# A change to a kernel

A Trainium2 kernel in raw Bass. Each change is traced through the code before it is run; then its result is given, and at the end why.

## The inputs

From the reference program:

~~~python
D_MODEL = 1024
BATCH = 1
SEQ = 256
DEPTH = 2
HEAD_DIM = 64
MOBA_HEADS = 8
SWA_HEADS = 8
SWA_KV_HEADS = 2
MOBA_WIDTH = MOBA_HEADS * HEAD_DIM
SWA_WIDTH = SWA_HEADS * HEAD_DIM
SWA_KV_WIDTH = SWA_KV_HEADS * HEAD_DIM
MIX_WIDTH = MOBA_WIDTH + SWA_WIDTH
IN_WIDTH = 3 * MOBA_WIDTH + SWA_WIDTH + 2 * SWA_KV_WIDTH
MOBA_BLOCK = 256
MOBA_TOPK = 3
MOBA_Q_CHUNK = 32
SWA_WINDOW = 128
D_FF = -(-8 * D_MODEL // (3 * 256)) * 256
ROPE_THETA = 10000.0
EPS = 1e-6
NEG_INF = -1e30
SPLIT_OFFSETS = [MOBA_WIDTH, 2 * MOBA_WIDTH, 3 * MOBA_WIDTH,
                 3 * MOBA_WIDTH + SWA_WIDTH, 3 * MOBA_WIDTH + SWA_WIDTH + SWA_KV_WIDTH]
kernel_name = "hymba_moba_swa_sink_sandwich_trunk"
_drawn_inputs = setup_inputs
def setup_inputs(seed: int = 0) -> dict:
    key = jax.random.key(seed)
    ks = jax.random.split(key, 16)
    f32 = jnp.float32
    def nrm(k, shape, scale):
        return jax.random.normal(k, shape, f32) * scale
    def gain(k, width):
        return 1.0 + 0.05 * jax.random.normal(k, (DEPTH, width), f32)
    return {
        "x": jax.random.normal(ks[0], (BATCH, SEQ, D_MODEL), f32),
        "w_in": nrm(ks[1], (DEPTH, D_MODEL, IN_WIDTH), D_MODEL ** -0.5),
        "b_in": nrm(ks[2], (DEPTH, IN_WIDTH), 0.02),
        "w_out": nrm(ks[3], (DEPTH, MIX_WIDTH, D_MODEL), MIX_WIDTH ** -0.5),
        "g_attn_pre": gain(ks[4], D_MODEL),
        "g_attn_post": gain(ks[5], D_MODEL),
        "g_moba_out": gain(ks[6], MOBA_WIDTH),
        "g_swa_out": gain(ks[7], SWA_WIDTH),
        "attn_sinks": nrm(ks[8], (DEPTH, SWA_HEADS), 0.5),
        "g_ffn_pre": gain(ks[9], D_MODEL),
        "g_ffn_post": gain(ks[10], D_MODEL),
        "w_gate": nrm(ks[11], (DEPTH, D_MODEL, D_FF), D_MODEL ** -0.5),
        "w_up": nrm(ks[12], (DEPTH, D_MODEL, D_FF), D_MODEL ** -0.5),
        "w_down": nrm(ks[13], (DEPTH, D_FF, D_MODEL), D_FF ** -0.5),
    }
def setup_inputs(seed=0):
    import zlib
    import numpy as np
    out = dict(_drawn_inputs(seed))
    spreads = {}
    factors = {'attn_sinks': 3.348}
    for name, (base, spread) in spreads.items():
        noise = np.random.default_rng([zlib.crc32(name.encode()), seed]).standard_normal(out[name].shape)
        drawn = base * np.exp(spread * noise) if base else spread * noise
        out[name] = __import__('jax').numpy.asarray(drawn.astype(out[name].dtype))
    for name, factor in factors.items():
        out[name] = (out[name] * factor).astype(out[name].dtype)
    return out
~~~

## The kernel

This version passes the check below. Parts that the changes do not touch are left out, as marked.

~~~python
from contextlib import ExitStack
import concourse.bass as bass
from concourse import mybir
F32 = mybir.dt.float32
F32R = mybir.dt.float32r
BF16 = mybir.dt.bfloat16
ACT = mybir.ActivationFunctionType
ALU = mybir.AluOpType
AX = mybir.AxisListType
P = 128
D = 1024
T = 2
SEQ = P * T
HEAD = 64
HEADS = 8
GROUP = HEADS * HEAD
KV = 2 * HEAD
IN = 4 * GROUP + 2 * KV
FF = 2816
BANK = 512
SCALE = HEAD ** -0.5
EPS = 1e-6
NEG = -1e30
MOBA, SWA = 0, 1
BLOCK = 2048
BLOCKS = [("in", 0, 8, 3 * GROUP + GROUP, 256)]
for col in (3 * GROUP, GROUP, 0, 2 * GROUP):
    BLOCKS += [("in", k, 4, col, BANK) for k in (0, 4)]
FIRST_OUT = len(BLOCKS)
BLOCKS += [("out", k, 4, col, BANK) for k in (4, 0) for col in (0, BANK)]
FIRST_FFN = len(BLOCKS)
FFN_CHUNKS = -(-FF // BANK)
# ... lines 33 to 35 left out
FIRST_DOWN = len(BLOCKS)
KF = FF // P
KF_OWN = 20
BLOCKS += [("down", k, 2, 0, D) for k in range(0, KF, 2)]
NB = len(BLOCKS)
PROJ_COLS = [(4 * GROUP, 256), (3 * GROUP, BANK), (GROUP, BANK), (0, BANK), (2 * GROUP, BANK)]
RAW = 3
SLOTS = 4
SKIP_AT = 38
def slot(b, slots=SLOTS):
    return b % slots if b < SKIP_AT else (b - NB) % slots
def before(b, slots=SLOTS):
    c = b - 1
    while slot(c % NB, slots) != slot(b, slots):
        c -= 1
    return c
def freed_by(b):
    needs = [max(before(x) for x in range(c + 1)) for c in range(NB)]
    return [c for c in range(NB) if needs[c] == b]
def completes(b, t):
    m, k0, nk, col, n = BLOCKS[b]
    if m == "down":
        return [("down", t, c) for c in range(2)] if k0 + nk == KF else []
    if m == "out":
        return [("out", t, col // BANK)] if k0 == 0 else []
    if k0 + nk < D // P:
        return []
    return [("proj", (b + 1) // 2, t)] if m == "in" else [(m, col // BANK, t)]
ROUNDS = [(0, (0, 1, 2, 3)), (1, (0, 1)), (1, (2, 3))]
class Order:
    def __init__(self, names):
        self.names = list(names)
        self.at = {n: i for i, n in enumerate(self.names)}
        self.n = len(self.names)
        self.said = 0
    def tick(self, name):
        assert self.names[self.said % self.n] == name, (self.names[self.said % self.n], name)
        self.said += 1
    def before(self, L, name):
        return L * self.n + self.at[name]
    def done(self, L, name):
        return L * self.n + self.at[name] + 1
HOLDS = [[] for _ in range(8)]
# ... lines 79 to 103 left out
BANK_OF = {name: b for b in range(8) for name in HOLDS[b]}
def trunk(nc, x_in, w_in, b_in, w_out, g_attn_pre, g_attn_post, g_moba, g_swa, sinks_in,
          g_ffn_pre, g_ffn_post, w_gate, w_up, w_down, cos_in, sin_in, out):
    depth = w_in.shape[0]
    weights = {"in": w_in, "out": w_out, "gate": w_gate, "up": w_up, "down": w_down}
    with ExitStack() as ctx:
        def sb(name, shape, dt=F32):
            return ctx.enter_context(nc.sbuf_tensor(name, shape, dt))
        def sem(name):
            return ctx.enter_context(nc.semaphore(name))
# ... lines 114 to 121 left out
        gain_b = sb("gain_b", [P, D])
# ... lines 123 to 130 left out
        silu = [work[:, 6 + t, :] for t in range(T)]
# ... lines 132 to 146 left out
        ss_y, rstd_y = norms[:, 4:8].rearrange("p (t c) -> p t c", t=T), norms[:, 8:10]
        ss_o, rstd_o = norms[:, 10:12], norms[:, 12:14]
        constants = sb("constants", [P, 2])
        minus_half, eps = constants[:, 0:1], constants[:, 1:2]
        junk = [[silu[t].bitcast(BF16) for t in range(T)], [rope_tmp.bitcast(BF16)] * T]
        bank = [ctx.enter_context(nc.psum_tensor(f"bank{b}", [P, BANK], F32)) for b in range(8)]
# ... lines 153 to 160 left out
        places_free = sem("places_free")
        out_done = sem("out_done")
        const_ready = sem("const_ready")
        hi_ready = sem("hi_ready")
        lo_ready = sem("lo_ready")
        block_used = sem("block_used")
        full = [sem(f"full{b}") for b in range(8)]
        drained = [sem(f"drained{b}") for b in range(8)]
        hiT_ready = sem("hiT_ready")
        x_ready = sem("x_ready")
        rows_ready = sem("rows_ready")
        squares_x = sem("squares_x")
        rstd_x_ready = sem("rstd_x_ready")
        squares_y = sem("squares_y")
        rstd_y_ready = sem("rstd_y_ready")
        rotated = sem("rotated")
        max_ready = sem("max_ready")
        sink_arg_ready = sem("sink_arg_ready")
        sink_exp_ready = sem("sink_exp_ready")
        probsT_used = sem("probsT_used")
        o_ready = sem("o_ready")
        rstd_o_ready = sem("rstd_o_ready")
        o_scaled = sem("o_scaled")
        eps_added = sem("eps_added")
        pool_step = sem("pool_step")
        dve_step = sem("dve_step")
        HELD = [Order(names) for names in HOLDS]
        RAW_IN = [Order([b for b in range(NB) if slot(b, RAW) == n]) for n in range(RAW)]
        USED = Order([b for b in range(NB) if not completes(b, T - 1)])
        tiles = [(ph, t) for ph in range(2) for t in range(T)]
        X_READY, ROWS, SQ_X, R_X, R_Y = (Order(tiles) for _ in range(5))
        SQ_Y = Order([(ph, t, c) for ph, t in tiles for c in range(2)])
        groups = [(SWA, 0), (SWA, 1), (MOBA, 0), (MOBA, 1)]
        O_READY, R_O, O_SCALED = (Order(groups) for _ in range(3))
        ROTATED = Order([(0, 0), (1, 0), (0, 1), (1, 1), (2, 0), (2, 1), (3, 0), (3, 1)])
        rounds = [(g, r) for g in (SWA, MOBA) for r in range(3)]
        MAX = Order(rounds)
        PV = Order([(g, r, j) for g, r in rounds for j in range(2) if r == 1 or j == 0])
        SINK_ARG, SINK_EXP = Order([0, 1]), Order([0, 1])
        HIT = Order([("ht", 0, 0, 0), ("ht", 0, 0, 1), ("ht", 0, 1, 0), ("ht", 0, 1, 1), ("mix", SWA, 0),
                     ("mix", SWA, 1), ("mix", MOBA, 0), ("mix", MOBA, 1), ("ht", 1, 0, 0), ("ht", 1, 0, 1),
                     ("ht", 1, 1, 0), ("ht", 1, 1, 1)] + [("ft", c, t) for c in range(FFN_CHUNKS) for t in range(T)])
        def transposed(name):
            if name[0] == "ht":
                return actT, 4 * name[3], 4, name[2]
            if name[0] == "mix":
                return actT, 4 * name[1], 4, name[2]
            if 4 * name[1] < KF_OWN:
                return fT, 4 * name[1], 4, name[2]
            return actT, 4 * name[1] - KF_OWN, KF - 4 * name[1], name[2]
        def tokens(t):
            return slice(t * P, (t + 1) * P)
        def broadcast(row, width):
            return row.rearrange("(a n) -> a n", a=1).broadcast_to([P, width])
        block = ctx.enter_context(nc.Block())
        @block.sync
        def _(sp):
            def place_free(sem, count):
                sp.wait_ge(sem, count)
                sp.sem_inc(places_free, 1)
            def load_block(L, b, wait=True):
                m, k, nk, col, n = BLOCKS[b]
                r = slot(b, RAW)
                if wait:
                    place_free(lo_ready, L * NB + before(b, RAW) + 1)
                sp.dma_start(raw[:, r, :].rearrange("p (k n) -> p k n", k=nk),
                             weights[m][L, k * P:(k + nk) * P, col:col + n].rearrange("(k p) n -> p k n", p=P)
                             ).then_inc(raw_in[r], 16)
            def load_bias(L, ci):
                col, n = PROJ_COLS[ci]
                sp.dma_start(bias[:, ci % 2, 0:n], broadcast(b_in[L, col:col + n], n)).then_inc(bias_in[ci % 2], 16)
            def load_sinks(L):
                sp.dma_start(sinks[:].rearrange("p j i -> p (j i)"), broadcast(sinks_in[L], HEADS)
                             ).then_inc(sinks_loaded, 16)
            def projected(L, ci, t):
                name = ("proj", ci, t)
                place_free(drained[BANK_OF[name]], HELD[BANK_OF[name]].done(L, name) + 1)
            sp.dma_start(x[:, 0, :], x_in[0, 0:P, :]).then_inc(x_in_done[0], 16)
            sp.dma_start(gain_a[:], broadcast(g_attn_pre[0], D)).then_inc(gain_a_in, 16)
            load_block(0, 0, wait=False)
            load_block(0, 1, wait=False)
            load_block(0, 2, wait=False)
            load_bias(0, 0)
            sp.dma_start(x[:, 1, :], x_in[0, P:SEQ, :]).then_inc(x_in_done[1], 16)
            load_block(0, 3)
            sp.dma_start(cos[:], cos_in.rearrange("(t p) n -> p t n", p=P)).then_inc(tables_in, 16)
            sp.dma_start(sin[:], sin_in.rearrange("(t p) n -> p t n", p=P)).then_inc(tables_in, 16)
            load_sinks(0)
            load_bias(0, 1)
            for L in range(depth):
                for b in range(RAW + 1, NB):
                    load_block(L, b)
                    if b == 6:
                        place_free(rows_ready, ROWS.done(L, (0, 1)))
                        sp.dma_start(gain_a[:, 0:GROUP], broadcast(g_moba[L], GROUP)).then_inc(gain_a_in, 16)
                        sp.dma_start(gain_a[:, GROUP:D], broadcast(g_swa[L], GROUP)).then_inc(gain_a_in, 16)
                        sp.dma_start(gain_b[:], broadcast(g_attn_post[L], D)).then_inc(gain_b_in, 16)
                    if b == 7:
                        projected(L, 0, 1)
# ... lines 260 to 266 left out
                    if b == 15:
                        projected(L, 4, 1)
                        sp.dma_start(gain_ffn, broadcast(g_ffn_pre[L], D)).then_inc(gain_ffn_in, 16)
                    if b == 24:
                        place_free(x_ready, X_READY.done(L, (0, 1)))
                        sp.dma_start(gain_b[:], broadcast(g_ffn_post[L], D)).then_inc(gain_b_in, 16)
                if L < depth - 1:
                    following = L + 1
                    place_free(rows_ready, ROWS.done(L, (1, 1)))
                    sp.dma_start(gain_a[:], broadcast(g_attn_pre[following], D)).then_inc(gain_a_in, 16)
                    load_bias(following, 0)
                    load_bias(following, 1)
                    load_sinks(following)
                    for b in range(RAW + 1):
                        load_block(following, b)
            for t in range(T):
                sp.wait_ge(x_ready, X_READY.done(depth - 1, (1, t)))
                sp.dma_start(out[0, tokens(t), :], x[:, t, :]).then_inc(out_done, 16)
            sp.wait_ge(out_done, 16 * T)
        @block.gpsimd
        def _(pool):
            for b in range(8):
                pool.sem_inc(drained[b], 1)
            pool.sem_inc(block_used, USED.n)
            nc.gpsimd.memset(ident[:], 0.0).then_inc(const_ready, 1)
            nc.gpsimd.memset(masks[:], 0.0).then_inc(const_ready, 1)
            nc.gpsimd.memset(minus_half, -0.5).then_inc(const_ready, 1)
            nc.gpsimd.memset(eps, EPS).then_inc(const_ready, 1)
            pool.wait_ge(const_ready, 4)
            nc.gpsimd.affine_select(out=ident[:], in_=ident[:], compare_op=ALU.not_equal, fill=1.0, base=0,
                                    pattern=[[-1, P]], channel_multiplier=1).then_inc(const_ready, 1)
            for n in (1, 3):
                nc.gpsimd.affine_select(out=masks[:, n, :], in_=masks[:, n, :], compare_op=ALU.is_ge, fill=NEG,
                                        base=0, pattern=[[-1, P]], channel_multiplier=1).then_inc(const_ready, 1)
            nc.gpsimd.affine_select(out=masks[:, 2, :], in_=masks[:, 2, :], compare_op=ALU.is_gt, fill=NEG,
                                    base=0, pattern=[[1, P]], channel_multiplier=-1).then_inc(const_ready, 1)
            PER_LAYER = 20
            n_step = [0]
            def link(L, ins):
                n_step[0] += 1
                ins.then_inc(pool_step, 1)
                pool.wait_ge(pool_step, n_step[0])
            def rotate(L, ci, t):
                if ci == 0:
                    src = stage[t][:, 0:KV].rearrange("p (j i d) -> p j i d", j=2, i=1)
                    dst = roped[t][:, 0:KV].rearrange("p (i j d) -> p j i d", j=2, i=1)
                else:
                    src = stage[t].rearrange("p (j i d) -> p j i d", j=2, i=4)
                    dst = roped[t].rearrange("p (i j d) -> p j i d", j=2, i=4)
# ... lines 316 to 321 left out
                x1, x2 = src[:, :, :, 0:half], src[:, :, :, half:HEAD]
                pool.wait_ge(drained[BANK_OF["proj", ci, t]],
                             HELD[BANK_OF["proj", ci, t]].done(L, ("proj", ci, t)) + 1)
                if ci:
                    b = BANK_OF["qk", ci - 1, t]
                    pool.wait_ge(full[b], HELD[b].done(L, ("qk", ci - 1, t)))
                if (ci, t) != ROTATED.names[0]:
                    pool.wait_ge(rotated, ROTATED.before(L, (ci, t)))
                nc.gpsimd.tensor_tensor(dst[:, :, :, 0:half], x1, c, ALU.mult)
                nc.gpsimd.tensor_tensor(tmp[0], x2, s, ALU.mult)
                nc.gpsimd.tensor_tensor(dst[:, :, :, half:HEAD], x2, c, ALU.mult)
                link(L, nc.gpsimd.tensor_tensor(tmp[1], x1, s, ALU.mult))
                nc.gpsimd.tensor_tensor(dst[:, :, :, 0:half], dst[:, :, :, 0:half], tmp[0], ALU.subtract)
                nc.gpsimd.tensor_tensor(dst[:, :, :, half:HEAD], dst[:, :, :, half:HEAD], tmp[1], ALU.add
                                        ).then_inc(rotated, 1)
                ROTATED.tick((ci, t))
            def rms_x(L, ph, t):
                pool.wait_ge(squares_x, SQ_X.done(L, (ph, t)))
                nc.gpsimd.tensor_tensor(ss_x[:, t:t + 1], ss_x[:, t:t + 1], eps, ALU.add).then_inc(eps_added, 1)
                pool.wait_ge(eps_added, R_X.done(L, (ph, t)))
                nc.gpsimd.tensor_tensor(rstd_x[:, t:t + 1], ss_x[:, t:t + 1], minus_half, ALU.pow
                                        ).then_inc(rstd_x_ready, 1)
                R_X.tick((ph, t))
            def rms_y(L, ph, t):
                pool.wait_ge(squares_y, SQ_Y.done(L, (ph, t, 0)))
                link(L, nc.gpsimd.tensor_tensor(ss_y[:, t, 0:1], ss_y[:, t, 0:1], eps, ALU.add))
                pool.wait_ge(squares_y, SQ_Y.done(L, (ph, t, 1)))
                link(L, nc.gpsimd.tensor_tensor(ss_y[:, t, 0:1], ss_y[:, t, 0:1], ss_y[:, t, 1:2], ALU.add))
                nc.gpsimd.tensor_tensor(rstd_y[:, t:t + 1], ss_y[:, t, 0:1], minus_half, ALU.pow
                                        ).then_inc(rstd_y_ready, 1)
                R_Y.tick((ph, t))
            def rms_o(L, g, t):
                b = BANK_OF["pv", g, t]
                pool.wait_ge(drained[b], HELD[b].done(L, ("pv", g, t)) + 1)
                link(L, nc.gpsimd.tensor_tensor(ss_o[:, t:t + 1], ss_o[:, t:t + 1], eps, ALU.add))
                nc.gpsimd.tensor_tensor(rstd_o[:, t:t + 1], ss_o[:, t:t + 1], minus_half, ALU.pow
                                        ).then_inc(rstd_o_ready, 1)
                R_O.tick((g, t))
            pool.wait_ge(const_ready, 8)
            rms_x(0, 0, 0)
            pool.wait_ge(tables_in, 32)
            rms_x(0, 0, 1)
            for L in range(depth):
# ... lines 365 to 374 left out
                rms_o(L, MOBA, 0)
                rms_o(L, MOBA, 1)
                rms_y(L, 0, 0)
                rms_x(L, 1, 0)
                rms_y(L, 0, 1)
                rms_x(L, 1, 1)
                rms_y(L, 1, 0)
                if L < depth - 1:
                    rms_x(L + 1, 0, 0)
                rms_y(L, 1, 1)
                if L < depth - 1:
                    rms_x(L + 1, 0, 1)
                assert n_step[0] == (L + 1) * PER_LAYER, n_step
        @block.scalar
        def _(act):
            def hi(L, b, wait=True):
                r = slot(b, RAW)
                act.wait_ge(raw_in[r], RAW_IN[r].done(L, b) * 16)
                last = before(b)
                if last < 0 and completes(last % NB, T - 1):
                    pass
                elif completes(last % NB, T - 1):
                    name = completes(last, T - 1)[-1]
                    act.wait_ge(full[BANK_OF[name]], HELD[BANK_OF[name]].done(L, name))
                elif wait:
                    act.wait_ge(block_used, USED.done(L, last % NB) + (USED.n if last >= 0 else 0))
                nc.scalar.activation(w["h"][:, slot(b), :], raw[:, r, :], ACT.Copy).then_inc(hi_ready, 1)
            def after(L, b):
                for c in freed_by(b):
                    hi(L, c)
            def hiT(L, name):
                b = BANK_OF[name]
                dst, k, nk, t = transposed(name)
                act.wait_ge(full[b], HELD[b].done(L, name))
                nc.scalar.activation(dst["h"][:, k:k + nk, tokens(t)],
                                     bank[b][:, 0:nk * P].rearrange("p (k n) -> p k n", k=nk), ACT.Copy
                                     ).then_inc(hiT_ready, 1)
                HIT.tick(name)
            def sum_x(L, ph, t):
                nc.scalar.activation(junk[ph][t], x[:, t, :], ACT.Square, scale=D ** -0.5,
                                     accum_out=ss_x[:, t:t + 1]).then_inc(squares_x, 1)
                SQ_X.tick((ph, t))
            def sum_y(L, ph, t, halves=(0, 1)):
                for c in halves:
                    name = ("down" if ph else "out", t, c)
                    b = BANK_OF[name]
                    act.wait_ge(full[b], HELD[b].done(L, name))
                    nc.scalar.activation(y[t][:, c, :], bank[b][:], ACT.Square, scale=D ** -0.5,
                                         accum_out=ss_y[:, t, c:c + 1]).then_inc(squares_y, 1)
                    SQ_Y.tick((ph, t, c))
            def keep_qk(L, ci, t):
                b = BANK_OF["qk", ci, t]
                act.wait_ge(full[b], HELD[b].done(L, ("qk", ci, t)))
                dst = (kT[SWA], qT[SWA], kT[MOBA], qT[MOBA])[ci]
                n = dst.shape[1]
                nc.scalar.activation(dst[:, :, tokens(t)], bank[b][:, 0:n * P].rearrange("p (i n) -> p i n", i=n),
                                     ACT.Copy).then_inc(drained[b], 1)
            def exps(L, g, r):
                t, pairs = ROUNDS[r]
                keys = P * (t + 1)
                act.wait_ge(max_ready, MAX.done(L, (g, r)))
                for j in range(2):
                    if (g, r) != (SWA, 0):
                        pg, pr = rounds[rounds.index((g, r)) - 1]
                        act.wait_ge(full[4 + j], HELD[4 + j].done(L, ("pt", pg, pr, j)))
                    for n, i in enumerate(pairs):
                        last = nc.scalar.activation(probs[:, j, n * keys:(n + 1) * keys],
                                                    bank[4 + j][:, n * keys:(n + 1) * keys], ACT.Exp,
                                                    bias=neg_max[:, g, t, j, i:i + 1], scale=1.0,
                                                    accum_out=row_sum[:, g, t, j, i:i + 1])
                    last.then_inc(drained[4 + j], 1)
            def keep_probsT(L, g, r):
                act.wait_ge(full[4], HELD[4].done(L, ("pt", g, r, 0)))
                if (g, r) != (SWA, 0):
                    pg, pr = rounds[rounds.index((g, r)) - 1]
                    act.wait_ge(probsT_used, PV.done(L, (pg, pr, 0)))
                nc.scalar.activation(probsT[:, 0, :], bank[4][:], ACT.Copy).then_inc(drained[4], 1)
            def sink_exps(L, t):
                act.wait_ge(sink_arg_ready, SINK_ARG.done(L, t))
                nc.scalar.activation(sink_exp[:], sink_exp[:], ACT.Exp).then_inc(sink_exp_ready, 1)
                SINK_EXP.tick(t)
            def sum_o(L, g, t):
                b = BANK_OF["pv", g, t]
                act.wait_ge(o_ready, O_READY.done(L, (g, t)))
                nc.scalar.activation(bank[b][:], o[t], ACT.Square, scale=GROUP ** -0.5, accum_out=ss_o[:, t:t + 1]
                                     ).then_inc(drained[b], 1)
            def silus(L, c, t):
                n = min(BANK, FF - c * BANK)
                b = BANK_OF["gate", c, t]
                act.wait_ge(full[b], HELD[b].done(L, ("gate", c, t)))
                if c == 0:
                    act.wait_ge(rstd_x_ready, R_X.done(L, (1, t)))
                else:
                    bu = BANK_OF["up", c - 1, t]
                    act.wait_ge(drained[bu], HELD[bu].done(L, ("up", c - 1, t)) + 1)
                nc.scalar.activation(silu[t][:, 0:n], bank[b][:, 0:n], ACT.Silu, scale=rstd_x[:, t:t + 1]
                                     ).then_inc(drained[b], 1)
            act.wait_ge(x_in_done[0], 16)
            sum_x(0, 0, 0)
# ... lines 474 to 481 left out
            for L in range(depth):
# ... lines 483 to 524 left out
                hiT(L, ("mix", MOBA, 1))
                act.wait_ge(x_ready, X_READY.done(L, (0, 0)))
                sum_x(L, 1, 0)
                after(L, 10)
# ... lines 529 to 533 left out
                after(L, 12)
                act.wait_ge(x_ready, X_READY.done(L, (0, 1)))
                sum_x(L, 1, 1)
                hiT(L, ("ht", 1, 1, 0))
# ... lines 538 to 558 left out
                sum_y(L, 1, 0)
                if L < depth - 1:
                    hi(L + 1, 0)
                    act.wait_ge(x_ready, X_READY.done(L, (1, 0)))
                    sum_x(L + 1, 0, 0)
                    hiT(L + 1, ("ht", 0, 0, 0))
                    hiT(L + 1, ("ht", 0, 0, 1))
                    hi(L + 1, 1)
                    hi(L + 1, 2)
                sum_y(L, 1, 1)
                if L < depth - 1:
                    hi(L + 1, 3)
                    act.wait_ge(x_ready, X_READY.done(L, (1, 1)))
                    sum_x(L + 1, 0, 1)
        @block.vector
        def _(dve):
            PER_LAYER = 12
            n_step = [0]
            def link(L, ins):
                n_step[0] += 1
                ins.then_inc(dve_step, 1)
                dve.wait_ge(dve_step, n_step[0])
            def lo(L, b):
                dve.wait_ge(hi_ready, L * NB + b + 1)
                nc.vector.tensor_tensor(w["l"][:, slot(b), :], raw[:, slot(b, RAW), :],
                                        w["h"][:, slot(b), :].bitcast(F32), ALU.subtract).then_inc(lo_ready, 1)
            def after(L, b):
                for c in freed_by(b):
                    lo(L, c)
            def loT(L, name):
                b = BANK_OF[name]
                dst, k, nk, t = transposed(name)
                dve.wait_ge(hiT_ready, HIT.done(L, name))
                nc.vector.tensor_tensor(dst["l"][:, k:k + nk, tokens(t)],
                                        bank[b][:, 0:nk * P].rearrange("p (k n) -> p k n", k=nk),
                                        dst["h"][:, k:k + nk, tokens(t)].bitcast(F32), ALU.subtract
                                        ).then_inc(drained[b], 1)
            def scale_rows(L, ph, t):
                if ph == 0:
                    dve.wait_ge(gain_a_in, (L * 3 + 1) * 16)
                else:
                    dve.wait_ge(gain_ffn_in, (L + 1) * 16)
                gain = gain_ffn if ph else gain_a[:]
                nc.vector.tensor_tensor(y[t].rearrange("p a n -> p (a n)"), x[:, t, :], gain, ALU.mult
                                        ).then_inc(rows_ready, 1)
                ROWS.tick((ph, t))
            def project(L, ci, t):
                b = BANK_OF["proj", ci, t]
                n = PROJ_COLS[ci][1]
                if t == 0:
                    dve.wait_ge(bias_in[ci % 2], (L * (3 - ci % 2) + ci // 2 + 1) * 16)
                if ci == 0:
                    dve.wait_ge(rstd_x_ready, R_X.done(L, (0, t)))
                dve.wait_ge(full[b], HELD[b].done(L, ("proj", ci, t)))
                if 0 < ci < 4:
                    dve.wait_ge(rotated, ROTATED.done(L, (ci - 1, t)))
                dst = v[MOBA][:, t, :] if ci == 4 else stage[t][:, 0:n]
                if ci == 0:
                    n = KV
                    nc.vector.scalar_tensor_tensor(v[SWA][:, t, :], bank[b][:, KV:2 * KV], rstd_x[:, t:t + 1],
                                                   bias[:, 0, KV:2 * KV], ALU.mult, ALU.add)
                nc.vector.scalar_tensor_tensor(dst[:, 0:n], bank[b][:, 0:n], rstd_x[:, t:t + 1],
                                               bias[:, ci % 2, 0:n], ALU.mult, ALU.add).then_inc(drained[b], 1)
            def maxima(L, g, r):
                t, pairs = ROUNDS[r]
                n = len(pairs)
                i = slice(pairs[0], pairs[0] + n)
                keys = P * (t + 1)
                if t == 0:
                    mask = masks[:, 1:2, :]
                else:
                    mask = masks[:, 0:2, :] if g == MOBA else masks[:, 2:4, :]
                mask = mask.rearrange("p a n -> p (a n)")
                if g == SWA and r == 0:
                    dve.wait_ge(sinks_loaded, (L + 1) * 16)
                for j in range(2):
                    dve.wait_ge(full[4 + j], HELD[4 + j].done(L, ("scores", g, r, j)))
                    for q, head in enumerate(pairs):
                        own = bank[4 + j][:, q * keys:(q + 1) * keys]
                        ins = nc.vector.tensor_tensor_reduce(
                            own, own, mask, SCALE, sinks[:, j, head:head + 1] if g == SWA else NEG,
                            ALU.add, ALU.max, top[:, j, head:head + 1])
                link(L, ins)
                nc.vector.tensor_scalar(neg_max[:, g, t, :, i], top[:, :, i], -1.0, None, ALU.mult
                                        ).then_inc(max_ready, 1)
                MAX.tick((g, r))
                if g == SWA and r != 1:
                    dve.wait_ge(max_ready, MAX.done(L, (g, r)))
                    nc.vector.tensor_tensor(sink_exp[:], sinks[:], neg_max[:, g, t, :, :], ALU.add
                                            ).then_inc(sink_arg_ready, 1)
                    SINK_ARG.tick(t)
            def keep_probsT(L, g, r):
                dve.wait_ge(full[5], HELD[5].done(L, ("pt", g, r, 1)))
                if (g, r) != (SWA, 0):
                    pg, pr = rounds[rounds.index((g, r)) - 1]
                    if pr != 1:
                        dve.wait_ge(full[7], HELD[7].done(L, ("pv", pg, ROUNDS[pr][0])))
                    else:
                        dve.wait_ge(probsT_used, PV.done(L, (pg, pr, 1)))
                nc.vector.tensor_copy(probsT[:, 1, :], bank[5][:]).then_inc(drained[5], 1)
            def normalise(L, g, t):
                b = BANK_OF["pv", g, t]
                sums = row_sum[:, g, t, :, :].rearrange("p j i -> p (j i)")
                dve.wait_ge(full[b], HELD[b].done(L, ("pv", g, t)))
                if g == SWA:
                    dve.wait_ge(sink_exp_ready, SINK_EXP.done(L, t))
                    link(L, nc.vector.tensor_tensor(sums, sums, sink_exp[:].rearrange("p j i -> p (j i)"), ALU.add))
                link(L, nc.vector.reciprocal(sums, sums))
                nc.vector.tensor_tensor(o[t].rearrange("p (h d) -> p h d", h=HEADS),
                                        bank[b][:].rearrange("p (h d) -> p h d", h=HEADS),
                                        sums.unsqueeze(2).broadcast_to([P, HEADS, HEAD]), ALU.mult
                                        ).then_inc(o_ready, 1)
                O_READY.tick((g, t))
            def scale_o(L, g, t):
                if (g, t) == (SWA, 0):
                    dve.wait_ge(gain_a_in, (L * 3 + 3) * 16)
                dve.wait_ge(rstd_o_ready, R_O.done(L, (g, t)))
                nc.vector.scalar_tensor_tensor(o[t], o[t], rstd_o[:, t:t + 1], gain_a[:, g * GROUP:(g + 1) * GROUP],
                                               ALU.mult, ALU.mult).then_inc(o_scaled, 1)
                O_SCALED.tick((g, t))
            def scale_y(L, ph, t):
                for c in range(2):
                    name = ("down" if ph else "out", t, c)
                    b = BANK_OF[name]
                    if (t, c) == (0, 0):
                        dve.wait_ge(gain_b_in, (L * 2 + ph + 1) * 16)
                    dve.wait_ge(squares_y, SQ_Y.done(L, (ph, t, c)))
                    nc.vector.tensor_tensor(y[t][:, c, :], bank[b][:], gain_b[:, c * BANK:(c + 1) * BANK], ALU.mult
                                            ).then_inc(drained[b], 1)
            def update_x(L, ph, t):
                b = BANK_OF["down" if ph else "out", t, 1]
                dve.wait_ge(drained[b], HELD[b].done(L, ("down" if ph else "out", t, 1)) + 1)
                dve.wait_ge(rstd_y_ready, R_Y.done(L, (ph, t)))
                nc.vector.scalar_tensor_tensor(x[:, t, :], y[t].rearrange("p a n -> p (a n)"), rstd_y[:, t:t + 1],
                                               x[:, t, :], ALU.mult, ALU.add).then_inc(x_ready, 1)
                X_READY.tick((ph, t))
            def swiglu(L, c, t):
                n = min(BANK, FF - c * BANK)
                b = BANK_OF["up", c, t]
                dve.wait_ge(full[b], HELD[b].done(L, ("up", c, t)))
                bg = BANK_OF["gate", c, t]
                dve.wait_ge(drained[bg], HELD[bg].done(L, ("gate", c, t)) + 1)
                if c:
                    bt = BANK_OF["ft", c - 1, t]
                    dve.wait_ge(full[bt], HELD[bt].done(L, ("ft", c - 1, t)))
                nc.vector.scalar_tensor_tensor(f[t][:, 0:n], bank[b][:, 0:n], rstd_x[:, t:t + 1], silu[t][:, 0:n],
                                               ALU.mult, ALU.mult).then_inc(drained[b], 1)
            dve.wait_ge(x_in_done[0], 16)
            scale_rows(0, 0, 0)
# ... lines 708 to 710 left out
            lo(0, 1)
            lo(0, 2)
            dve.wait_ge(x_in_done[1], 16)
            scale_rows(0, 0, 1)
            for L in range(depth):
                project(L, 0, 0)
                lo(L, 3)
                project(L, 1, 0)
                loT(L, ("ht", 0, 1, 0))
                loT(L, ("ht", 0, 1, 1))
                project(L, 0, 1)
                after(L, 0)
                after(L, 1)
                maxima(L, SWA, 0)
                project(L, 1, 1)
                after(L, 2)
                keep_probsT(L, SWA, 0)
                after(L, 3)
                project(L, 2, 0)
                normalise(L, SWA, 0)
                project(L, 2, 1)
                maxima(L, SWA, 1)
                after(L, 4)
                keep_probsT(L, SWA, 1)
                project(L, 3, 0)
                maxima(L, SWA, 2)
                scale_o(L, SWA, 0)
                keep_probsT(L, SWA, 2)
                after(L, 5)
                project(L, 3, 1)
                after(L, 6)
                normalise(L, SWA, 1)
                maxima(L, MOBA, 0)
                project(L, 4, 0)
                scale_o(L, SWA, 1)
                loT(L, ("mix", SWA, 0))
                keep_probsT(L, MOBA, 0)
                after(L, 7)
                normalise(L, MOBA, 0)
                maxima(L, MOBA, 1)
                project(L, 4, 1)
                loT(L, ("mix", SWA, 1))
                keep_probsT(L, MOBA, 1)
                scale_o(L, MOBA, 0)
                after(L, 8)
                loT(L, ("mix", MOBA, 0))
                maxima(L, MOBA, 2)
                keep_probsT(L, MOBA, 2)
                normalise(L, MOBA, 1)
                scale_y(L, 0, 0)
                scale_o(L, MOBA, 1)
                update_x(L, 0, 0)
                loT(L, ("mix", MOBA, 1))
                dve.wait_ge(x_ready, X_READY.done(L, (0, 0)))
                scale_rows(L, 1, 0)
                after(L, 9)
# ... lines 767 to 771 left out
                update_x(L, 0, 1)
                dve.wait_ge(x_ready, X_READY.done(L, (0, 1)))
                scale_rows(L, 1, 1)
                after(L, 12)
# ... lines 776 to 797 left out
                for b in range(FIRST_DOWN + 1, NB - 4):
                    after(L, b)
                scale_y(L, 1, 0)
                update_x(L, 1, 0)
                if L < depth - 1:
                    dve.wait_ge(x_ready, X_READY.done(L, (1, 0)))
                    scale_rows(L + 1, 0, 0)
                    lo(L + 1, 0)
                    loT(L + 1, ("ht", 0, 0, 0))
                    loT(L + 1, ("ht", 0, 0, 1))
                    lo(L + 1, 1)
                    lo(L + 1, 2)
                scale_y(L, 1, 1)
                update_x(L, 1, 1)
                if L < depth - 1:
                    dve.wait_ge(x_ready, X_READY.done(L, (1, 1)))
                    scale_rows(L + 1, 0, 1)
                assert n_step[0] == (L + 1) * PER_LAYER, n_step
        @block.tensor
        def _(pe):
            def claim(L, name):
                b = BANK_OF[name]
                HELD[b].tick(name)
                pe.wait_ge(drained[b], HELD[b].before(L, name) + 1)
                return bank[b]
            def landed(L, name):
                b = BANK_OF[name]
                pe.wait_ge(drained[b], HELD[b].done(L, name) + 1)
            def multiply(L, t, b, halves=(0, 1)):
                m, k0, nk, col, n = BLOCKS[b]
                first = k0 == (4 if m == "out" else 0)
                final = completes(b, t)
                if m == "in":
                    names = [("proj", (b + 1) // 2, t)]
                elif m == "down":
                    names = [("down", t, c) for c in range(2)]
                elif m == "out":
                    names = [("out", t, col // BANK)]
                else:
                    names = [(m, col // BANK, t)]
                if halves[0] == 0:
                    if t == 0:
                        pe.wait_ge(lo_ready, L * NB + b + 1)
                    if first:
                        for name in names:
                            claim(L, name)
                left, at = (fT, k0) if m == "down" else (actT, k0)
                if m == "down" and k0 >= KF_OWN:
                    left, at = actT, k0 - KF_OWN
                n = min(n, BANK)
                right = {s: w[s][:, slot(b), :].rearrange("p (k n) -> p k n", k=nk) for s in "hl"}
                steps = [(k, s, r, name) for k in range(halves[0] * nk // 2, (halves[-1] + 1) * nk // 2)
                         for s, r in (("h", "h"), ("h", "l"), ("l", "h")) for name in names]
                if final:
                    steps.sort(key=lambda step: names.index(step[3]))
                for k, s, r, name in steps:
                    c = name[2] if m == "down" else 0
                    ins = nc.tensor.matmul(bank[BANK_OF[name]][:, 0:n], left[s][:, at + k, tokens(t)],
                                           right[r][:, k, c * BANK:c * BANK + n],
                                           start=first and k == 0 and (s, r) == ("h", "h"),
                                           stop=name in final and k == nk - 1 and (s, r) == ("l", "h"))
                    if name in final and k == nk - 1 and (s, r) == ("l", "h"):
                        ins.then_inc(full[BANK_OF[name]], 1)
                if t == T - 1 and halves[-1] == 1 and not final:
                    ins.then_inc(block_used, 1)
                    USED.tick(b)
            def transpose(L, name, src, n):
                out_ = claim(L, name)
                for q in range(n):
                    ins = nc.tensor.transpose(out_[:, q * P:(q + 1) * P], src(q), ident[:])
                ins.then_inc(full[BANK_OF[name]], 1)
            def rows(L, ph, t):
                pe.wait_ge(rows_ready, ROWS.done(L, (ph, t)))
                for half in range(2):
                    transpose(L, ("ht", ph, t, half), lambda q: y[t][:, half, q * P:(q + 1) * P], 4)
            def qk(L, ci, t):
                pe.wait_ge(rotated, ROTATED.done(L, (ci, t)))
                transpose(L, ("qk", ci, t), lambda q: roped[t][:, q * P:(q + 1) * P], 1 if ci == 0 else 4)
            def scores(L, g, r):
                t, pairs = ROUNDS[r]
                keys = P * (t + 1)
                last_q, last_k = (("qk", 1, t), ("qk", 0, t)) if g == SWA else (("qk", 3, t), ("qk", 2, t))
                for name in (last_q, last_k):
                    landed(L, name)
                for j in range(2):
                    claim(L, ("scores", g, r, j))
                for n, i in enumerate(pairs):
                    for j in range(2):
                        side = slice(j * HEAD, (j + 1) * HEAD)
                        last = n == len(pairs) - 1
                        ins = nc.tensor.matmul(bank[4 + j][:, n * keys:(n + 1) * keys], qT[g][side, i, tokens(t)],
                                               kT[g][side, i if g == MOBA else 0, 0:keys], start=n == 0, stop=last)
                        if last:
                            ins.then_inc(full[4 + j], 1)
            def probs_transposed(L, g, r, j):
                pe.wait_ge(drained[4 + j], HELD[4 + j].done(L, ("scores", g, r, j)) + 1)
                transpose(L, ("pt", g, r, j), lambda q: probs[:, j, q * P:(q + 1) * P], 4)
            def values(L, g, r, j):
                t, pairs = ROUNDS[r]
                if r < 2 and j == 0:
                    claim(L, ("pv", g, t))
                landed(L, ("pt", g, r, j))
                b = BANK_OF["pv", g, t]
                blocks = t + 1
                if j == 0:
                    ci = 0 if g == SWA else 4
                    landed(L, ("proj", ci, t))
                for n, i in enumerate(pairs):
                    h = 4 * j + i
                    cols = slice(h * HEAD, (h + 1) * HEAD) if g == MOBA else slice(j * HEAD, (j + 1) * HEAD)
                    for kb in range(blocks):
                        at = (n * blocks + kb) * P
                        ins = nc.tensor.matmul(bank[b][:, h * HEAD:(h + 1) * HEAD], probsT[:, j, at:at + P],
                                               v[g][:, kb, cols], start=kb == 0, stop=kb == blocks - 1)
                if j == 1 and r != 1:
                    ins.then_inc(full[b], 1)
                else:
                    ins.then_inc(probsT_used, 1)
                    PV.tick((g, r, j))
            def mix(L, g, t):
                pe.wait_ge(o_scaled, O_SCALED.done(L, (g, t)))
                transpose(L, ("mix", g, t), lambda q: o[t][:, q * P:(q + 1) * P], 4)
            def f_transposed(L, c, t):
                b = BANK_OF["up", c, t]
                pe.wait_ge(drained[b], HELD[b].done(L, ("up", c, t)) + 1)
                transpose(L, ("ft", c, t), lambda q: f[t][:, q * P:(q + 1) * P], min(4, KF - 4 * c))
            def rows_landed(L, ph, t):
                for half in range(2):
                    landed(L, ("ht", ph, t, half))
            pe.wait_ge(const_ready, 8)
            rows(0, 0, 0)
            for L in range(depth):
                rows_landed(L, 0, 0)
                multiply(L, 0, 0)
                multiply(L, 0, 1)
                multiply(L, 0, 2)
                rows(L, 0, 1)
                qk(L, 0, 0)
                multiply(L, 0, 3)
                rows_landed(L, 0, 1)
                multiply(L, 1, 0)
                qk(L, 1, 0)
                multiply(L, 1, 1)
                multiply(L, 1, 2)
                scores(L, SWA, 0)
                multiply(L, 1, 3)
                qk(L, 0, 1)
                multiply(L, 0, 4, (0,))
                probs_transposed(L, SWA, 0, 0)
                multiply(L, 0, 4, (1,))
                probs_transposed(L, SWA, 0, 1)
# ... lines 949 to 957 left out
                probs_transposed(L, SWA, 1, 1)
                qk(L, 2, 0)
                multiply(L, 0, 6, (1,))
                values(L, SWA, 1, 0)
                values(L, SWA, 1, 1)
                scores(L, SWA, 2)
                multiply(L, 1, 5)
                qk(L, 2, 1)
                multiply(L, 1, 6, (0,))
                probs_transposed(L, SWA, 2, 0)
                probs_transposed(L, SWA, 2, 1)
                multiply(L, 1, 6, (1,))
                values(L, SWA, 2, 0)
                values(L, SWA, 2, 1)
                multiply(L, 0, 7)
                qk(L, 3, 0)
                multiply(L, 0, 8, (0,))
                scores(L, MOBA, 0)
                qk(L, 3, 1)
                multiply(L, 0, 8, (1,))
                multiply(L, 1, 7, (0,))
                mix(L, SWA, 0)
                multiply(L, 1, 7, (1,))
                probs_transposed(L, MOBA, 0, 0)
                probs_transposed(L, MOBA, 0, 1)
                multiply(L, 1, 8, (0,))
                values(L, MOBA, 0, 0)
# ... lines 985 to 1056 left out
def kernel(**inputs):
# ... lines 1058 to 1069 left out
    args = [nc.dram_tensor("in_" + n, a.shape, mybir.dt.from_np(a.dtype), kind="ExternalInput").ap()
            for n, a in arrays.items()]
    args.append(nc.dram_tensor("out", (1, SEQ, D), F32, kind="ExternalOutput").ap())
# ... lines 1073 to 1076 left out
~~~

## The check

Each version is built for the chip and then run in the instruction-level simulator with its race detector on. The run must end, and the outputs must be finite and agree with the reference within bounds. A version can fail by a data race, a semaphore race, a deadlock, NaN or inf, wrong values, a read of memory that it has not written, or a refusal by the build. The simulator fills memory that was never written with NaN and refuses most reads of bytes that still belong to an earlier tile.

## Change 1, to the kernel above

~~~diff
--- before.py
+++ after.py
@@ -182,6 +182,7 @@
         rstd_o_ready = sem("rstd_o_ready")
         o_scaled = sem("o_scaled")
         eps_added = sem("eps_added")
+        half_ready = sem("half_ready")
         pool_step = sem("pool_step")
         dve_step = sem("dve_step")
         HELD = [Order(names) for names in HOLDS]
@@ -279,10 +280,13 @@
                     load_sinks(following)
                     for b in range(RAW + 1):
                         load_block(following, b)
-            for t in range(T):
-                sp.wait_ge(x_ready, X_READY.done(depth - 1, (1, t)))
-                sp.dma_start(out[0, tokens(t), :], x[:, t, :]).then_inc(out_done, 16)
-            sp.wait_ge(out_done, 16 * T)
+            sp.wait_ge(x_ready, X_READY.done(depth - 1, (1, 0)))
+            sp.dma_start(out[0, tokens(0), :], x[:, 0, :]).then_inc(out_done, 16)
+            for c in range(2):
+                sp.wait_ge(half_ready, c + 1)
+                cols = slice(c * BANK, (c + 1) * BANK)
+                sp.dma_start(out[0, tokens(1), cols], x[:, 1, cols]).then_inc(out_done, 16)
+            sp.wait_ge(out_done, 16 * 3)
         @block.gpsimd
         def _(pool):
             for b in range(8):
@@ -300,7 +304,6 @@
                                         base=0, pattern=[[-1, P]], channel_multiplier=1).then_inc(const_ready, 1)
             nc.gpsimd.affine_select(out=masks[:, 2, :], in_=masks[:, 2, :], compare_op=ALU.is_gt, fill=NEG,
                                     base=0, pattern=[[1, P]], channel_multiplier=-1).then_inc(const_ready, 1)
-            PER_LAYER = 20
             n_step = [0]
             def link(L, ins):
                 n_step[0] += 1
@@ -346,8 +349,7 @@
                 pool.wait_ge(squares_y, SQ_Y.done(L, (ph, t, 0)))
                 link(L, nc.gpsimd.tensor_tensor(ss_y[:, t, 0:1], ss_y[:, t, 0:1], eps, ALU.add))
                 pool.wait_ge(squares_y, SQ_Y.done(L, (ph, t, 1)))
-                link(L, nc.gpsimd.tensor_tensor(ss_y[:, t, 0:1], ss_y[:, t, 0:1], ss_y[:, t, 1:2], ALU.add))
-                nc.gpsimd.tensor_tensor(rstd_y[:, t:t + 1], ss_y[:, t, 0:1], minus_half, ALU.pow
+                nc.gpsimd.tensor_scalar(rstd_y[:, t:t + 1], ss_y[:, t, 0:1], ss_y[:, t, 1:2], -0.5, ALU.add, ALU.pow
                                         ).then_inc(rstd_y_ready, 1)
                 R_Y.tick((ph, t))
             def rms_o(L, g, t):
@@ -384,7 +386,6 @@
                 rms_y(L, 1, 1)
                 if L < depth - 1:
                     rms_x(L + 1, 0, 1)
-                assert n_step[0] == (L + 1) * PER_LAYER, n_step
         @block.scalar
         def _(act):
             def hi(L, b, wait=True):
@@ -419,7 +420,8 @@
                     name = ("down" if ph else "out", t, c)
                     b = BANK_OF[name]
                     act.wait_ge(full[b], HELD[b].done(L, name))
-                    nc.scalar.activation(y[t][:, c, :], bank[b][:], ACT.Square, scale=D ** -0.5,
+                    into = silu[c] if (L, ph, t) == (depth - 1, 1, 1) else y[t][:, c, :]
+                    nc.scalar.activation(into, bank[b][:], ACT.Square, scale=D ** -0.5,
                                          accum_out=ss_y[:, t, c:c + 1]).then_inc(squares_y, 1)
                     SQ_Y.tick((ph, t, c))
             def keep_qk(L, ci, t):
@@ -572,7 +574,6 @@
                     sum_x(L + 1, 0, 1)
         @block.vector
         def _(dve):
-            PER_LAYER = 12
             n_step = [0]
             def link(L, ins):
                 n_step[0] += 1
@@ -692,6 +693,20 @@
                 nc.vector.scalar_tensor_tensor(x[:, t, :], y[t].rearrange("p a n -> p (a n)"), rstd_y[:, t:t + 1],
                                                x[:, t, :], ALU.mult, ALU.add).then_inc(x_ready, 1)
                 X_READY.tick((ph, t))
+            def finish_half(c):
+                name = ("down", 1, c)
+                b = BANK_OF[name]
+                dve.wait_ge(full[b], HELD[b].done(depth - 1, name))
+                nc.vector.tensor_tensor(y[1][:, c, :], bank[b][:], gain_b[:, c * BANK:(c + 1) * BANK], ALU.mult
+                                        ).then_inc(drained[b], 1)
+                if c == 0:
+                    return
+                dve.wait_ge(rstd_y_ready, R_Y.done(depth - 1, (1, 1)))
+                dve.wait_ge(drained[b], HELD[b].done(depth - 1, name) + 1)
+                for q in range(2):
+                    cols = slice(q * BANK, (q + 1) * BANK)
+                    nc.vector.scalar_tensor_tensor(x[:, 1, cols], y[1][:, q, :], rstd_y[:, 1:2], x[:, 1, cols],
+                                                   ALU.mult, ALU.add).then_inc(half_ready, 1)
             def swiglu(L, c, t):
                 n = min(BANK, FF - c * BANK)
                 b = BANK_OF["up", c, t]
@@ -720,13 +735,13 @@
                 loT(L, ("ht", 0, 1, 1))
                 project(L, 0, 1)
                 after(L, 0)
+                project(L, 1, 1)
+                maxima(L, SWA, 0)
                 after(L, 1)
-                maxima(L, SWA, 0)
-                project(L, 1, 1)
                 after(L, 2)
                 keep_probsT(L, SWA, 0)
+                project(L, 2, 0)
                 after(L, 3)
-                project(L, 2, 0)
                 normalise(L, SWA, 0)
                 project(L, 2, 1)
                 maxima(L, SWA, 1)
@@ -736,8 +751,8 @@
                 maxima(L, SWA, 2)
                 scale_o(L, SWA, 0)
                 keep_probsT(L, SWA, 2)
+                project(L, 3, 1)
                 after(L, 5)
-                project(L, 3, 1)
                 after(L, 6)
                 normalise(L, SWA, 1)
                 maxima(L, MOBA, 0)
@@ -807,12 +822,14 @@
                     loT(L + 1, ("ht", 0, 0, 1))
                     lo(L + 1, 1)
                     lo(L + 1, 2)
-                scale_y(L, 1, 1)
-                update_x(L, 1, 1)
-                if L < depth - 1:
+                if L == depth - 1:
+                    finish_half(0)
+                    finish_half(1)
+                else:
+                    scale_y(L, 1, 1)
+                    update_x(L, 1, 1)
                     dve.wait_ge(x_ready, X_READY.done(L, (1, 1)))
                     scale_rows(L + 1, 0, 1)
-                assert n_step[0] == (L + 1) * PER_LAYER, n_step
         @block.tensor
         def _(pe):
             def claim(L, name):
@@ -932,8 +949,8 @@
                 multiply(L, 0, 1)
                 multiply(L, 0, 2)
                 rows(L, 0, 1)
+                multiply(L, 0, 3)
                 qk(L, 0, 0)
-                multiply(L, 0, 3)
                 rows_landed(L, 0, 1)
                 multiply(L, 1, 0)
                 qk(L, 1, 0)
@@ -967,9 +984,10 @@
                 probs_transposed(L, SWA, 2, 0)
                 probs_transposed(L, SWA, 2, 1)
                 multiply(L, 1, 6, (1,))
+                multiply(L, 0, 7, (0,))
                 values(L, SWA, 2, 0)
                 values(L, SWA, 2, 1)
-                multiply(L, 0, 7)
+                multiply(L, 0, 7, (1,))
                 qk(L, 3, 0)
                 multiply(L, 0, 8, (0,))
                 scores(L, MOBA, 0)
~~~

### Trace

1. The hunks in order.
   - A new semaphore `half_ready`.
   - `sync` stores `x[:, 0, :]` whole and `x[:, 1, :]` as two 512-column pieces; `out_done` target becomes 48.
   - Pool: `PER_LAYER` and its assert go; `rms_y` fuses add and pow into one `tensor_scalar` on `ss_y`, `rstd_y`.
   - ACT: for `(depth - 1, 1, 1)`, `sum_y` writes its squares to `silu[c]` in place of `y[1][:, c, :]`.
   - DVE: assert gone; new `finish_half` touches the `("down", 1, c)` banks, `y[1]`, `gain_b`, `x`, `drained`, `half_ready`.
   - DVE order: `project(1,1)`, `project(2,0)`, `project(3,1)` move earlier, and `after(1)` moves behind `maxima(SWA,0)`.
   - DVE tail: `finish_half(0)`, `finish_half(1)` replace `scale_y`/`update_x` in the last layer.
   - PE: `multiply(0,3)` before `qk(0,0)`; `multiply(0,7)` split around `values(SWA,2,*)`.

2. Does the output tail count properly? The x_ready target for `(1, 0)` with depth 2 is 4 + 2 + 1 = 7. The `(1,1)` tick no longer occurs in the last layer; the only printed wait that used that eighth increment was the old store, which is removed. `half_ready` is raised by two consecutive DVE instructions, to 1 after columns 0–511 and 2 after 512–1023. ScalarE and VectorE queues are strict FIFO, so the value 1 means the first half. Three DMAs raise `out_done` to 48, and only the full 48 is awaited. This closes.

3. Is `rms_y` still ordered and legal? The add of `eps` is inside `link`, so `pool.wait_ge(pool_step, n_step[0])` orders the first column. `pool.wait_ge(squares_y, SQ_Y.done(L, (ph, t, 1)))` orders `ss_y[:, t, 1:2]`. The new instruction computes (a + eps + b) to the power -0.5, the same value as before. Its operands are fp32 [P, 1] in SBUF, one pointer and one immediate. `ss_y[:, t, 0:1]` is not written by this instruction, and the next writer, a later `sum_y`, follows `rstd_y_ready` through the x update and the matmuls. `n_step` falls by four per layer (20 to 16), and the assert on 20 is gone; the waits use the live count. The DVE step drops no link, so only its assert goes. No fault here.

4. Can the DVE reorder starve a producer? `project(1,1)` waits on proj(1,1), completed by `multiply(L, 1, 2)`, issued before `scores(L, SWA, 0)`; so it does not need `maxima`. It also waits on ROTATED.done((0,1)) = 3 in layer 0. Rotation (1,0) first needs `qk(0,0)` full, which now follows `multiply(0,3)`; that needs `lo(3)`, issued on DVE just after `project(0,0)`. Rotation (0,1) needs `project(0,1)`, already earlier on DVE. No cycle on the printed lines.

5. What of the delayed `after(1)`? `freed_by(1)` gives block 5, so `lo(5)` follows `maxima(SWA,0)`. `scores(SWA,0)` and the PE work before it use blocks 0–3. Loading raw block 8 needs `lo(5)`, but block 8 is freed by block 4, later. `project(2,0)` waits on proj(2,0), completed by the second half of `multiply(0,4)`, before `probs_transposed(SWA,0,1)`, which `keep_probsT(SWA,0)` already requires. `project(3,1)` needs proj(3,1) from `multiply(1,6,(1,))`; that needs `lo(6)`, and neither needs `lo(9)`. These close, with ACT's middle order left out.

6. PE order: `multiply(0,7,(0,))` needs `lo(7)`, issued by `after(3)`, earlier than `keep_probsT(SWA,2)` on DVE. It claims proj(4,0) ahead of the values. The HOLDS lists are left out, so the previous holder of that bank cannot be read; `pv(SWA,1)` was already claimed in round 1, and the values use `BANK_OF["pv", g, t]`. Accumulation resumes in the second half with `start` false for k ≥ 2. `qk(0,0)` and proj(2,0) swap only across their own claims; a shared bank would trip `tick`, which the printed lines do not show. No failure follows.

7. The new ACT target: are `silu[0]`, `silu[1]` free? Their readers are `swiglu`. ACT writes after `full` of `("down", 1, c)`. The final down matmul follows every earlier PE instruction, including the last `ft` transposes, which follow the swiglu drains. So readers are done. Shape: `work[:, 6 + c, :]` takes 512 columns, as `silu[t][:, 0:n]` with n = 512 shows. The full layout of `work` is left out. The move frees `y[1]` from a write-write hazard: DVE writes `y[1][:, c, :]` while ACT writes `silu[c]`.

8. `finish_half` data dependences. The gain is awaited earlier by `scale_y(L, 1, 0)` on the same queue (target (2L + 2) × 16). `y[1][:, 1, :]` is awaited by `drained[b]` at `done + 1`, matching the seed of 1. The write of half 0 lies one DVE instruction earlier and is covered by FIFO completion. `rstd_y` is awaited by `R_Y.done(depth - 1, (1, 1))` = 8. No missing writer.

9. What orders the two readers of the down bank? The old `scale_y` had `dve.wait_ge(squares_y, SQ_Y.done(L, (ph, t, c)))` before its bank read. The new code has only `dve.wait_ge(full[b], HELD[b].done(depth - 1, name))`. ACT's `sum_y` has `act.wait_ge(full[b], HELD[b].done(L, name))` and then reads `bank[b][:]`. Both are released by the same matmul increment, and both read all 512 columns on all 128 partitions.

10. Does anything else order them? On ACT, `sum_y(L, 1, 1)` follows `sum_y(L, 1, 0)` directly in the last layer. On DVE, `finish_half(0)` follows `update_x(L, 1, 0)`, which waits for the t = 0 statistics. Those t = 0 steps can finish while the PE works on the t = 1 down blocks, so both engines can then stand at the same `full[b]`. The wait on `rstd_y_ready`, which would follow ACT's squares, comes after both DVE bank reads. For c = 1 the case is the same.

11. Is read against read a conflict? The bytes themselves race on nothing, since neither access writes the bank. The Trainium skill's page "PSUM — Partial Sum Buffer" states that ScalarE and VectorE on one bank and quadrant at once raise `PSUM_COLLISION`, reads against reads included, with wrong data for the readers. In the printed code other handovers of a bank between ACT and DVE carry a wait: `hiT_ready` before `loT`, `max_ready` before `exps`, `o_ready` before `sum_o`. This one has lost its wait. Whether the simulator's detector counts two reads as a bank conflict is not settled by the code.

12. Weighing: order, counts, the fused power and the half stores close on printed lines. The one open place is the bank of `("down", 1, c)`, read by ACT and DVE under one `full[b]` with no order between them. It is a possible overlap in the last layer and a conflict by the chip's rule. The forecast is a PSUM bank conflict, reported as a race, with substantial doubt because both sides only read.

Verdict before the run: it fails with a data race (chance of passing: 45 in 100).

### Result

The version was refused by the build.

~~~text
AssertionError: tensor_scalar on nc.gpsimd: op0=add and op1=pow must each be one of bypass, add, subtract, mult, max, min, is_equal, is_gt, is_ge, is_le, is_lt, the Pool engine's TENSOR_SCALAR op set (neuron-cc: NCC_IXCG966 "Instruction engine check failed (Pool)"; a bit-vector op pair is a Vector-engine-only form there, NCC_IBIR766). not_equal and the bit-vector ops run on nc.vector.tensor_scalar; divide, pow, mod and abs_max on neither engine's tensor_scalar
  line 1091, in kernel: trunk(nc, *args)
  line 290, in trunk: @block.gpsimd
  line 379, in _: rms_y(L, 0, 0)
  line 352, in rms_y: nc.gpsimd.tensor_scalar(rstd_y[:, t:t + 1], ss_y[:, t, 0:1], ss_y[:, t, 1:2], -0.5, ALU.add, ALU.pow
~~~

## Trying a fix

The message refuses the `tensor_scalar` in `rms_y`: on `nc.gpsimd` its pair `ALU.add`, `ALU.pow` is not allowed, since `pow` is outside that instruction's op set on either engine. The first call, `rms_y(L, 0, 0)`, stops the build; step 3 took the form as legal. The fused line set it off. A repair must add both sums and then take the power, if it stays on Pool, with `tensor_tensor`, which Pool already uses with `minus_half` in `rms_x`; `link` can order the two. No other printed line has this form. Separately, as steps 9 and 10 found, `finish_half` reads the down bank under the same `full[b]` as ACT's `sum_y`, which the chip's bank rule forbids. Waiting there for `squares_y` orders the reads and implies `full`.

~~~diff
--- before.py
+++ after.py
@@ -350,5 +350,6 @@
                 link(L, nc.gpsimd.tensor_tensor(ss_y[:, t, 0:1], ss_y[:, t, 0:1], eps, ALU.add))
                 pool.wait_ge(squares_y, SQ_Y.done(L, (ph, t, 1)))
-                nc.gpsimd.tensor_scalar(rstd_y[:, t:t + 1], ss_y[:, t, 0:1], ss_y[:, t, 1:2], -0.5, ALU.add, ALU.pow
+                link(L, nc.gpsimd.tensor_tensor(ss_y[:, t, 0:1], ss_y[:, t, 0:1], ss_y[:, t, 1:2], ALU.add))
+                nc.gpsimd.tensor_tensor(rstd_y[:, t:t + 1], ss_y[:, t, 0:1], minus_half, ALU.pow
                                         ).then_inc(rstd_y_ready, 1)
                 R_Y.tick((ph, t))
@@ -697,5 +698,5 @@
                 name = ("down", 1, c)
                 b = BANK_OF[name]
-                dve.wait_ge(full[b], HELD[b].done(depth - 1, name))
+                dve.wait_ge(squares_y, SQ_Y.done(depth - 1, (1, 1, c)))
                 nc.vector.tensor_tensor(y[1][:, c, :], bank[b][:], gain_b[:, c * BANK:(c + 1) * BANK], ALU.mult
                                         ).then_inc(drained[b], 1)
~~~

The Pool pair is the one that passed before, and `link` counts its own steps, so the removed assert does not matter. The `squares_y` wait uses the old target, and ACT's squares need nothing that `finish_half` produces, so no cycle arises. The half stores, the `silu` target and the new orders stay. The build stopped before the PE block, so a `tick` mismatch or a race from the reordering could still appear where the bank lists are left out; passing is likelier. Chance of passing: 80 in 100.

The patched version passed the check.

The run confirms that the linked add and `tensor_tensor` power clear the refusal; no run tested the `squares_y` wait alone, and the patched version was not run on a chip. "A repair must add both sums" with `tensor_tensor` is too strict: `add` is allowed in `tensor_scalar`. The patch cures the fault, giving up the fusion and the overlap of the two bank reads. With DVE still waiting on `full[b]`, ACT waiting on `drained[b]` in the last layer's `t = 1` sums would order them too; on top of the patched DVE wait it would deadlock.

## Why change 1 failed

The operator rule decides and stands in the message: on `nc.gpsimd` both operators of a `tensor_scalar` must come from a listed set. `add` is in it, so the second operator alone breaks the rule. The block is assembled in Python, and the assertion stops the build there. Before the change the exponent was held in the tensor `minus_half` and the power was a `tensor_tensor`, a form that builds.

On a chip. The build refuses this version, so no program exists and nothing reaches a chip.

The trace in hindsight. Step 3 went wrong. It asked whether `rms_y` is "still ordered and legal" and answered with "Its operands are fp32 [P, 1] in SBUF, one pointer and one immediate", which tests dtype, shape and memory but not the operators. The passing `tensor_tensor` with `ALU.pow` and a dedicated `minus_half` tensor was a printed hint that the power took a tensor exponent; the operator rule itself stands only in the message.

The lost `squares_y` wait of steps 9 to 12 is real in the text, and the PSUM page does name reads against reads as a collision. The refusal came before any run, and the patched version restores the wait, so no run shows whether the check would have objected to that overlap. Step 12 counts "the fused power" among the things that close and calls the down bank "the one open place"; both statements fall with step 3.

Step 8 says the half-0 write to `y[1]` "is covered by FIFO completion". That holds through the wait on `drained[b]`, raised by the later half-1 instruction; without that wait queue order would not be enough, since by the VectorE page the DRAIN does not make a same-engine read-after-write safe.

To carry over. When a change writes a `tensor_scalar`, as here by fusing two Pool `tensor_tensor` steps, check each of `op0` and `op1` against that instruction's own operator set on that engine; `pow` working in `tensor_tensor` does not show that `tensor_scalar` takes it.
